# A change to a kernel

A Trainium2 kernel in raw Bass. Each change is traced through the code before it is run; then its result is given, and at the end why.

## The inputs

From the reference program:

~~~python
D_MODEL = 1024
BATCH = 1
SEQ = 256
DEPTH = 1
N_MEM = 256
SC_WIDTH = D_MODEL
SC_KERNEL = 3
CF_WIDTH = D_MODEL
CF_KERNEL = 31
XA_HEADS = 4
XA_HEAD_DIM = D_MODEL // XA_HEADS
PEER_HEADS = 8
PEER_NKEYS = 128
PEER_TOPK = 16
PEER_QDIM = 256
PEER_HALF = PEER_QDIM // 2
PEER_EXPERTS = PEER_NKEYS * PEER_NKEYS
PEER_CHUNK = 128
IN_COLS = 3 * SC_WIDTH + 2 * CF_WIDTH + 2 * D_MODEL
EPS = 1e-6
N_HEADS_A = 8
N_KV_A = 2
HEAD_DIM_A = 64
WINDOW = 128
BLOCK = 128
N_HEADS_B = 8
QK_NOPE = 64
QK_ROPE = 32
V_DIM_B = 64
Q_LORA = 256
KV_LORA = 128
ROPE_THETA = 10000.0
D_FF = 4 * D_MODEL
WIDTH_A = N_HEADS_A * HEAD_DIM_A
WIDTH_B = N_HEADS_B * V_DIM_B
KV_WIDTH_A = N_KV_A * HEAD_DIM_A
Q_HEAD_B = QK_NOPE + QK_ROPE
KV_HEAD_B = QK_NOPE + V_DIM_B
SPLITS = (D_MODEL, D_MODEL, WIDTH_A, KV_WIDTH_A, KV_WIDTH_A, Q_LORA, KV_LORA, QK_ROPE)
D_IN = int(sum(SPLITS))
SPLIT_IDX = tuple(int(i) for i in np.cumsum(SPLITS)[:-1])
_drawn_inputs = setup_inputs
def setup_inputs(seed=0):
    out = dict(first_inputs(seed))
    for name, value in second_inputs(seed + 1).items():
        if name != "x":
            out[name + "_2"] = value
    return out
def setup_inputs(seed=0):
    import zlib
    import numpy as np
    out = dict(_drawn_inputs(seed))
    spreads = {}
    factors = {'cf_b_pw1': 2.769,
     'cf_ln_g': 2.745,
     'cf_ln_b': 2.704,
     'norm_xa_g': 5.932,
     'norm_mem_g': 4.809,
     'q_a_norm_2': 7.439,
     'kv_a_norm_2': 4.657,
     'post_norm_mix_2': 3.743,
     'pre_norm_mlp_2': 12.825,
     'post_norm_mlp_2': 16.539,
     'sinks_2': 5.993}
    for name, (base, spread) in spreads.items():
        noise = np.random.default_rng([zlib.crc32(name.encode()), seed]).standard_normal(out[name].shape)
        drawn = base * np.exp(spread * noise) if base else spread * noise
        out[name] = __import__('jax').numpy.asarray(drawn.astype(out[name].dtype))
    for name, factor in factors.items():
        out[name] = (out[name] * factor).astype(out[name].dtype)
    return out
~~~

## The kernel

This version passes the check below. Parts that the changes do not touch are left out, as marked.

~~~python
from contextlib import ExitStack
import concourse.bass as bass
from concourse import mybir
F32, F32R, BF16 = mybir.dt.float32, mybir.dt.float32r, mybir.dt.bfloat16
I32, U32 = mybir.dt.int32, mybir.dt.uint32
ALU = mybir.AluOpType
ACT = mybir.ActivationFunctionType
AX = mybir.AxisListType.X
P = 128
SEQ = 256
D = 1024
DT = D // P
NC = SEQ // P
EPS = 1e-6
SCK, CFK = 3, 31
XH, XHD = 4, 256
PH, NKEYS, TOPK = 8, 128, 16
HA, HDA, KVA = 8, 64, 2
# ... lines 19 to 24 stand in the diff
PAIRS = PH // 2
SEEN = 3 * P
# ... lines 27 to 61 left out
def plan():
    p, split = [], {}
    def add(weight, blocks, name, per, engine, first=0):
        for n, b in enumerate(blocks):
            p.append((weight, b, [(name, first + n * per + j) for j in range(per)], engine))
    def other(name, n, engine, first=0):
        p.append((None, 0, [(name, first + i) for i in range(n)], engine))
# ... lines 69 to 85 left out
    for b in range(PH):
        add("w_peer_q", [b], "pq", 2, "act", 2 * b)
        if b == 0:
            other("hscore", 1, "act")
        if b == 1:
            other("hscore", 2 * NC - 1, "act", 1)
# ... lines 92 to 103 stand in the diff
        if i >= 3:
            other(("apv", "bpv")[(i - 3) // HA], 1, "dve", (i - 3) % HA)
        if i == 0:
            add("w_in_2", [9], "qa", 2, "act", 2)
# ... lines 108 to 117 left out
                split[gate_tile(t + 1)] = "w_in_2", t // 2
                p.append(("w_in_2", t // 2, [gate_tile(t)], "act"))
# ... lines 120 to 137 left out
LOAD_OF.update((tile, LOAD_AT[key]) for tile, key in SECOND_OF.items())
# ... lines 139 to 210 left out
def two_blocks(nc, T):
    ctx = ExitStack()
    with ctx:
        def sem(name):
            return ctx.enter_context(nc.semaphore(name))
        def sb(name, words, dt=F32):
            return ctx.enter_context(nc.sbuf_tensor(name, [P, words], dt))
        W = DT * SEQ
# ... lines 219 to 227 left out
        rstd = sb("rstd", SEQ)
        root_buf = sb("root_buf", SEQ)
        root_col = sb("root_col", NC)
        rstd_col = sb("rstd_col", NC)
        eps = sb("eps", 1)
        pos_row = sb("pos_row", SEQ)
        eps_squared = sb("eps_squared", 1)
        eps_cubed_root = sb("eps_cubed_root", 1)
# ... lines 236 to 241 stand in the diff
        sin_t = sb("sin_t", SEQ)
        cos_t = sb("cos_t", SEQ)
        turns = sb("turns", SEQ)
        probs = sb("probs", 2 * U2)
# ... lines 246 to 249 left out
        row_sum = sb("row_sum", 2 * NC)
        sink_e = sb("sink_e", 2 * NC)
        row_all = sb("row_all", 2 * NC)
        row_inv = sb("row_inv", 2 * NC)
        def shared(*tensors):
# ... lines 255 to 261 stand in the diff
        w_lo = sb("w_lo", RING * SLOT, F32R)
        x_hi_b, x_lo_b = sb("x_hi_b", W, F32R), sb("x_lo_b", W, F32R)
# ... lines 264 to 279 left out
        k_mem, v_mem, q_x, o_x, mem_raw = cf_in[:, 0:W], cx_in[:, 0:NC * D], c_buf, sig, cf_acc
# ... lines 281 to 289 left out
        def h_piece(c, k):
            return squares[:, c * D + k * P:c * D + (k + 1) * P]
# ... lines 292 to 300 left out
        (gate_a, gate_b, q_a, k_a, v_a, c_q, c_kv, k_r, q_b, k_b, alibi, v_b, o_a) = shared(
# ... lines 302 to 304 left out
            ("v_b", NC * HB * VHB, F32), ("o_a", 4 * SEQ, F32))
        lora_squares, seen_t = h_norm[:, 0:2 * U2], h_norm[:, 2 * U2:]
        def seen(buf, u):
# ... lines 308 to 313 stand in the diff
        x_hi.append(hid_hi)
        x_lo.append(hid_lo)
        psum = [ctx.enter_context(nc.psum_tensor(f"bank{i}", [P, 512], F32)) for i in range(8)]
# ... lines 317 to 320 left out
        H_STAT, X_STAT = psum[5], psum[6]
# ... lines 322 to 327 left out
        def k_of(name, lo=0, hi=None):
# ... lines 329 to 331 left out
        ident = k_of("ident")
        def ct(buf, i, width=SEQ):
            return buf[:, i * width:(i + 1) * width]
        def acc(name, i, width=SEQ):
            return ACC[TILE_AT[name, i] % 4][:, 0:width]
# ... lines 337 to 361 left out
        acc_ready = sem("acc_ready")
        acc_freed = {"act": sem("acc_freed_by_act"), "dve": sem("acc_freed_by_dve")}
# ... lines 364 to 407 left out
        y_added = sem("y_added")
        x_squared = sem("x_squared")
# ... lines 410 to 415 stand in the diff
        lora_normed = sem("lora_normed")
        inverse_ready = sem("inverse_ready")
# ... lines 418 to 425 left out
        def wait_drained(eng, name, i):
            engine, n = FREE_ORDER[TILE_AT[name, i]]
            eng.wait_ge(acc_freed[engine], n)
        def wait_tile(eng, name, i):
            eng.wait_ge(acc_ready, TILE_AT[name, i] + 1)
# ... lines 431 to 433 left out
        def wait_halves_free(eng, i):
            if i >= RING and LOADS[i - RING][0] == "w_down_2":
                eng.wait_ge(down_done, LOADS[i - RING][1] + 1)
            elif i >= RING and i - RING not in WHOLE and i - RING not in PLAIN:
                eng.wait_ge(acc_ready, LAST_TILE[i - RING] + 1)
            elif i - RING in WHOLE:
                eng.wait_ge(acc_ready, max(LAST_TILE[OCCUPANT[at]] for at in slots_of(i)[1:] if at < SLOTS - 2) + 1)
# ... lines 441 to 445 left out
        def whole(i):
# ... lines 447 to 458 left out
        def _(sp):
# ... lines 460 to 463 left out
            def load(i):
                name, b = LOADS[i]
                if i - RING in PLAIN:
                    sp.wait_ge(acc_ready, LAST_TILE[i - RING] + 1)
# ... lines 468 to 470 left out
                elif i - RING in WHOLE:
                    sp.wait_ge(acc_ready, LAST_TILE[OCCUPANT[slots_of(i)[0]]] + 1)
                sp.dma_start(ring(raw, i), T[name][b]).then_inc(raw_landed[i % RING], 16)
            def load_whole(i):
                name, b = LOADS[i]
                n, at = i - WHOLE[0], WHOLE_SLOT[i]
                if WHOLE_USE[i] > 1:
                    sp.wait_ge(acc_ready, LAST_TILE[WHOLE[at]] + 1)
# ... lines 479 to 482 left out
                sp.dma_start(whole(i), T[name][b]).then_inc(whole_landed[at], 16)
            sp.dma_start(vec[:], T["vecs"]).then_inc(vec_landed, 16)
            sp.dma_start(ident, T["consts"][:, 0:P]).then_inc(ident_landed, 16)
# ... lines 486 to 491 left out
            sp.dma_start(pos_i, T["positions_2"].to_broadcast([P, SEQ])).then_inc(pos_landed, 16)
# ... lines 493 to 496 left out
            for n in range(RING, PH):
                user = ("q", 7) if n < RING + 2 else ("xo", 3) if n < PH - 1 else ("xo", 5)
                sp.wait_ge(acc_ready, TILE_AT[user] + 1)
# ... lines 500 to 506 left out
            for i in range(WHOLE.stop, len(LOADS)):
                if i == LOAD_OF["up", 0]:
                    sp.wait_ge(acc_ready, TILE_AT["oa", 0] + 1)
                    sp.dma_start(gain_row[:, 0:D], T["post_gain"].to_broadcast([P, D])).then_inc(gain_landed, 16)
# ... lines 511 to 516 left out
            sp.wait_ge(out_stored, 2 * NC * 16)
        @block.gpsimd
        def _(pool):
# ... lines 520 to 525 stand in the diff
            g.memset(eps[:], EPS).then_inc(filled, 1)
            g.memset(eps_cubed_root[:], EPS ** 1.5).then_inc(filled, 1)
# ... lines 528 to 537 left out
            def gathers(head, stage_at, ks=range(TOPK), first=False):
                for k in ks:
                    if first:
                        if k >= ROWS_EARLY and LATE_PLACES[k - ROWS_EARLY] in QUERY_HOMES:
                            n = QUERY_HOMES.index(LATE_PLACES[k - ROWS_EARLY])
                            pool.wait_ge(acc_ready, LAST_TILE[QUERIES[n]] + 1)
# ... lines 544 to 563 left out
            for u in range(XH, XH + HA):
# ... lines 565 to 569 left out
                pool.wait_ge(alibi_scaled, u - XH + 1)
# ... lines 571 to 573 left out
        def _(pe):
            tile = [0]
            def open_tile(name, i):
                t = tile[0]
                assert TILE_AT[name, i] == t, (name, i, t)
                if t >= 4:
                    engine, n = FREE_ORDER[t - 4]
                    pe.wait_ge(acc_freed[engine], n)
                tile[0] += 1
                return ACC[t % 4]
# ... lines 584 to 588 left out
            def whole_slot(name, b):
                i = LOAD_AT[name, b]
                pe.wait_ge(whole_landed[WHOLE_SLOT[i]], 16 * WHOLE_USE[i])
                return whole(i)
            def linear_whole(name, which, wname, b, cols, lo=0, rows=P):
                w = whole_slot(wname, b)
                for j, i in enumerate(which):
                    out = open_tile(name, i)
                    for k in range(DT):
                        at = k * cols + lo + j * P
                        pe.wait_ge(h_ready, DT + k + 1)
                        mm = nc.tensor.matmul(by_chunk(out[0:rows, 0:SEQ]), w[:, at:at + rows], h_tile(k),
                                              start=(k == 0), stop=(k == DT - 1))
                    mm.then_inc(acc_ready, 1)
# ... lines 603 to 745 left out
            def sum_values(u):
# ... lines 747 to 750 left out
                if kind == "a":
                    r = slice(HDA * (h % 2), HDA * (h % 2) + HDA)
                    values, row, at, width = v_a, P, (h // 4) * HDA, HDA
                else:
                    r = slice(NOPE * (h % 2), NOPE * (h % 2) + NOPE)
                    values, row, at, width = v_b, HB * VHB, h * VHB, VHB
# ... lines 757 to 813 left out
            def key_scores(name, i, c, first, n):
# ... lines 815 to 820 left out
                mm.then_inc(*((acc_ready, 1) if name != "hscore" or i else (first_scored, 1)))
# ... lines 822 to 837 left out
            first_query(out, 0, 1).then_inc(acc_ready, 1)
# ... lines 839 to 842 left out
            first_query(out, 1, 1).then_inc(acc_ready, 2)
# ... lines 844 to 846 left out
            for n in range(4):
# ... lines 848 to 852 left out
                mm.then_inc(acc_ready, 1)
# ... lines 854 to 864 left out
            def add_rows(c, j, ks=range(TOPK), first=False, last=False):
                for k in ks:
                    pe.wait_ge(diag_ready, j * TOPK + (k + 1))
                    for t in range(DT):
                        mm = nc.tensor.matmul(ct(Y_ACC[c][t // 4], t % 4, P),
                                              expert_rows(k)[:, D + t * P:D + (t + 1) * P], ct(diag, k % DIAGS, P),
                                              start=first and k == 0 and t % 4 == 0, stop=last and k == TOPK - 1 and t % 4 == 3)
                        if last and k == TOPK - 1 and t == DT // 2 - 1:
# ... lines 873 to 879 stand in the diff
                                          start=(k == 0), stop=(k == DT - 1))
                mm.then_inc(x_stat, 1)
                for k in range(DT):
                    mm = nc.tensor.matmul(X_STAT[:, 0:P], mean_d[:], h_piece(c, k), start=(k == 0), stop=(k == DT - 1))
                mm.then_inc(x_stat, 1)
# ... lines 885 to 897 left out
            with pe.Fori(PH, 2 * PH - 1) as j:
                add_rows(1, j)
# ... lines 900 to 906 stand in the diff
                    pe.wait_ge(lora_squared, first + k + 1)
                    mm = nc.tensor.matmul(out[:, 0:SEQ], mean_d[:], ct(lora_squares, first + k),
                                          start=(k == 0), stop=(k == kt - 1))
                mm.then_inc(acc_ready, 1)
            def latent_keys():
                w = whole_slot("w_kv_b_2", 0)
                pe.wait_ge(lora_normed, 1)
                for heads in range(HB // 2):
                    out = open_tile("kn", heads)
                    nc.tensor.matmul(out[:, 0:SEQ], ct(w, heads, 2 * NOPE), c_kv[:],
                                     start=True, stop=True).then_inc(acc_ready, 1)
            def latent_values():
                w = whole_slot("w_kv_b_2", 0)
                for c in range(NC):
                    out = open_tile("vb", c)
                    nc.tensor.matmul(out[:, 0:HB * VHB], c_kv[:, c * P:(c + 1) * P], w[:, HB * NOPE:HB * KVHB],
                                     start=True, stop=True).then_inc(acc_ready, 1)
            def latent_queries(heads):
                w = whole_slot("w_q_b_2", 0)
                for h in heads:
# ... lines 927 to 932 left out
                    mm.then_inc(acc_ready, 1)
            def beside_attention(i):
# ... lines 935 to 943 left out
                    latent_queries(range(HB // 2, HB))
                    wait_drained(pe, "kn", HB // 2 - 1)
# ... lines 946 to 965 stand in the diff
                    if i == 0:
                        wait_drained(pe, "qa", 0)
# ... lines 968 to 1002 left out
            def x_by_token():
                pe.wait_ge(residual_added, DT)
                for n in range(4):
# ... lines 1006 to 1009 left out
                    mm.then_inc(acc_ready, 1)
# ... lines 1011 to 1025 left out
        def _(act):
# ... lines 1027 to 1041 left out
            def split_all(x, ready, src, at=0):
                for k in range(SPLITS[x][0]):
                    split_hi(x, k, ready, ct(src, at + k))
# ... lines 1045 to 1076 left out
            def drain(name, i, out, func=ACT.Copy, width=SEQ, bias=None, rows=slice(0, P), **more):
                ahead(name, i)
                wait_tile(act, name, i)
                if bias is not None:
                    more["bias"] = bias
                s.activation(out, acc(name, i, width)[rows, :], func, **more).then_inc(acc_freed["act"], 1)
# ... lines 1083 to 1098 left out
            def exponents(u):
                kind, h = UNITS[u]
                act.wait_ge(s_front, u + 1)
                for c in range(NC):
# ... lines 1103 to 1106 left out
                    if kind == "a":
                        s.activation(sink_e[:, at:at + 1], v("sinks_2", h), ACT.Exp,
                                     bias=neg_max[:, at:at + 1]).then_inc(s_sink, 1)
# ... lines 1110 to 1161 left out
            for i in range(8):
                normed_tile("ln_var")(i)
                s.activation(ct(cf_acc, i), ct(sig, i), ACT.Sigmoid, bias=v("cf_ln_b", i)).then_inc(ln_sig, 1)
# ... lines 1165 to 1183 left out
            split_all("o", drained_tile("xpv", lambda k: k // 2), o_x)
            s.activation(sink_e[:, 0:1], eps[:, 0:1], ACT.Sqrt)
            for i in range(8):
                ahead("xo", i)
                square_tile("peer", i, drained_tile("xo"), x_res)
                s.activation(ct(h_norm, i), ct(x_res, i), ACT.Copy, scale=v("norm_peer_g", i)).then_inc(peer_scaled, 1)
# ... lines 1190 to 1194 left out
            def drain_queries(*which):
                for b in which:
                    for i in (2 * b, 2 * b + 1):
                        drain("pq", i, ct(q_peer, i % 8))
            def drain_head_scores(h, c):
                drain("hscore", NC * h + c, ct(scores, 2 * c * PAIRS + h, 256), width=256, scale=rstd_col[:, c:c + 1])
            def drain_scores(pair, c):
                drain("score", NC * pair + c, ct(scores, c * PAIRS + pair, 512), width=512, scale=rstd_col[:, c:c + 1])
# ... lines 1203 to 1206 left out
            first_query(0).then_inc(acc_freed["act"], 1)
            act.wait_ge(inverted, BY_TOKEN.index("peer") + 1)
            act.wait_ge(first_scored, 1)
            s.activation(ct(scores, 0), acc("hscore", 0), ACT.Copy, scale=rstd_col[:, 0:1]).then_inc(first_score_out, 1)
            first_query(1).then_inc(acc_freed["act"], 2)
# ... lines 1212 to 1214 left out
            for i in range(4):
                drain("htok", i, h_tok[:, i * 512:(i + 1) * 512], width=512, scale=rstd_col[:, i // 2:i // 2 + 1])
# ... lines 1217 to 1222 left out
            def head(g_, side, groups=QUARTERS, which=slice(None)):
                for q, (lo, hi) in [*enumerate(groups)][which]:
                    act.wait_ge(dotted, g_ * TOPK + hi)
                    s.activation(gel[:, lo:hi], pre[:, side * TOPK + lo:side * TOPK + hi], ACT.Gelu).then_inc(gelu_done, 1)
                    act.wait_ge(weight_ready, g_ * (TOPK // GROUP) + (q + 1))
                    for k in range(lo, hi):
                        act.wait_ge(rows_free, g_ * TOPK + (k + 1))
                        s.activation(ct(diag, k % DIAGS, P), ident, ACT.Copy,
                                     scale=weight[:, side * TOPK + k:side * TOPK + k + 1]).then_inc(diag_ready, 1)
            def square_x(c):
                for half in range(2):
# ... lines 1234 to 1247 stand in the diff
            exp_gates(1)
            head(1, 1, which=slice(0, 1))
# ... lines 1250 to 1263 left out
            s.activation(sin_t[QHB:QWB, :], sin_t[NOPE:QHB, :], ACT.Sin).then_inc(rope_ready, 1)
            s.activation(cos_t[NOPE:QHB, :], cos_t[NOPE:QHB, :], ACT.Sin).then_inc(rope_ready, 1)
# ... lines 1266 to 1269 left out
                head(p * 2 + 1, 1)
            head(NC * PH - 2, 0, which=slice(0, 1))
# ... lines 1272 to 1284 stand in the diff
            def root_of_lora(name, kt):
                wait_tile(act, name, 0)
# ... lines 1287 to 1294 stand in the diff
            root_of_lora("kv_square", 1)
            wait_tile(act, "ka", 0)
            for kv in range(KVA):
                for half in range(2):
                    ins = s.activation(ct(k_a, kv)[half * HDA:(half + 1) * HDA, :],
                                       acc("ka", 0)[kv * HDA:(kv + 1) * HDA, :], ACT.Copy)
# ... lines 1301 to 1311 stand in the diff
                        drain("qa", n, ct(q_a, n))
                elif i == 2:
                    for c in range(NC):
                        drain("vb", c, ct(v_b, c, HB * VHB), width=HB * VHB)
                elif i in (3, 4):
                    for h in range(HB // 2 * (i - 3), HB // 2 * (i - 2)):
                        wait_tile(act, "qb", h)
                        s.activation(ct(q_b, h)[0:QWB, :], acc("qb", h)[0:QWB, :], ACT.Copy).then_inc(acc_freed["act"], 1)
                    if i == 4:
                        act.wait_ge(turned, 1)
                        for h in range(HB):
                            s.activation(ct(k_b, h)[NOPE:QHB, :], k_r[NOPE:QHB, :], ACT.Copy).then_inc(rope_ready, 1)
                for t in GATE_TILES.get(i, ()):
                    name, n = gate_tile(t)
                    drain(name, n, ct((gate_a, gate_b)[t // DT], n))
                if i == 13:
                    split_all("oa", drained_tile("apv", lambda k: 2 * k + 1), o_a)
# ... lines 1329 to 1346 left out
            split_all("ob", drained_tile("bpv", lambda k: 2 * k + 1), o_b)
# ... lines 1348 to 1356 left out
            for i in range(8):
                drain("wo", i, ct(h_norm, i))
# ... lines 1359 to 1366 left out
            s.activation(up_eps[:], STAT[:, 0:NC], ACT.Square, scale=EPS ** 0.5, bias=eps_cubed_root[:, 0:1]).then_inc(rooted, 1)
            for f in range(2 * FH):
# ... lines 1369 to 1372 left out
                s.activation(ct(hid_hi, f % FH), ct(hid, f % 4), ACT.Copy).then_inc(x_hi_ready, 1)
                for n in range(4 if f == 5 else 0):
                    drain("xtok", n, ct(x_tok, n, 512), width=512)
            act.wait_ge(acc_freed["act"], FREE_ORDER[TILE_AT["xtok", 3]][1])
            act.wait_ge(rooted, len(ROOTS))
            for c in range(NC):
# ... lines 1379 to 1382 left out
                s.activation(half_col[:, c:c + 1], sum_col[:, 2 * c:2 * c + 1], ACT.Identity, bias=up_eps[:, c:c + 1],
                             scale=1.0 / D).then_inc(half_scaled, 1)
# ... lines 1385 to 1392 left out
        def _(dve):
            w_ = nc.vector
            def link(ins, s=None):
                dve.wait_ge(*done(ins, dve_step if s is None else s))
# ... lines 1397 to 1414 left out
            def norm(name, src, gain, dst, by=None):
                inverse = rstd_of(name, by)
# ... lines 1417 to 1421 left out
            def split_lo(x, k, src, gain=None):
                _, pair, first, reader = SPLITS[x]
                if reader is not None and k == 0:
                    dve.wait_ge(acc_ready, TILE_AT[reader] + 1)
                dve.wait_ge(x_hi_ready, split_count(x, k))
                out, hi = ct(x_lo[pair], first + k), ct(x_hi[pair], first + k).bitcast(F32)
                if gain is None:
                    ins = w_.tensor_tensor(out, src, hi, ALU.subtract)
                else:
                    ins = w_.scalar_tensor_tensor(out=out, in0=src, scalar=v(gain, k), in1=hi,
                                                  op0=ALU.mult, op1=ALU.subtract)
                ins.then_inc(x_lo_ready, 1)
            def split_all(x, src):
                for k in range(SPLITS[x][0]):
                    split_lo(x, k, ct(src, k))
# ... lines 1437 to 1552 left out
            for i in range(8):
# ... lines 1554 to 1556 left out
                dve.wait_ge(*freed(w_.scalar_tensor_tensor(out=ct(gate_cf, i), in0=acc("pw", i), scalar=v("cf_b_pw2", i),
# ... lines 1558 to 1583 left out
            def softmax_memory():
                for i in range(XH + 3):
# ... lines 1586 to 1591 left out
                    if 1 <= i <= XH:
                        u = i - 1
                        both = slice(NC * (u % 2), NC * (u % 2) + NC)
                        dve.wait_ge(s_exp, NC * (u + 1))
                        link(w_.reciprocal(row_inv[:, both], row_sum[:, both]))
# ... lines 1597 to 1602 stand in the diff
                kind, h = UNITS[u]
                both = slice(NC * (u % 2), NC * (u % 2) + NC)
# ... lines 1605 to 1608 left out
                if kind == "a":
                    dve.wait_ge(alibi_ready, u - XH + 1)
                    scale, bias = HDA ** -0.5, seen(alibi, u)
                else:
                    scale, bias = QHB ** -0.5, k_of("causal")
# ... lines 1614 to 1622 left out
            def inverse_sums(u):
# ... lines 1624 to 1627 left out
                if kind == "a":
                    dve.wait_ge(s_sink, NC * (u - XH + 1))
                    link(w_.tensor_tensor(row_all[:, both], row_sum[:, both], sink_e[:, both], ALU.add))
                    total = row_all
                w_.reciprocal(row_inv[:, both], total[:, both]).then_inc(inverse_ready, 1)
            def take_values(u):
                kind, h = UNITS[u]
                name = PV_TILES[kind]
                wait_tile(dve, name, h)
                r = slice(HDA * (h % 2), HDA * (h % 2) + HDA)
# ... lines 1638 to 1644 stand in the diff
            def top16(rows, step):
                calls = (lambda x, w, ov, oi: w_.max(out=ov[:, 0:8], in_=x),
# ... lines 1647 to 1789 left out
            def rope_angles():
                link(w_.tensor_copy(pos_row[:], pos_i))
                link(w_.tensor_copy(pos_col[:], pos_ci[:]))
                for c in range(NC):
                    keys = (c + 1) * P
# ... lines 1795 to 1818 left out
            def products(g_, c, side, pieces=(), last=False, choose_at=None):
                pieces = iter(pieces)
                def weigh(q, lo, hi):
                    dve.wait_ge(gelu_done, g_ * (TOPK // GROUP) + (q + 1))
                    w_.tensor_tensor(weight[:, side * TOPK + lo:side * TOPK + hi], gel[:, lo:hi],
                                     gates[:, bass.ds(g_ * TOPK + lo, hi - lo)], ALU.mult).then_inc(weight_ready, 1)
# ... lines 1825 to 1855 left out
            def spread_gains():
                final, mix = v("final_norm_g", 0, DT), v("pre_norm_mix_2", 0, DT)
# ... lines 1858 to 1869 stand in the diff
            def scale_residual(c, inverse):
                for k in range(DT):
                    tok = scale_piece(c, k, inverse)
                return tok
            def norm_first_chunk():
                dve.wait_ge(x_rooted, 2)
                for part in range(2):
# ... lines 1877 to 1883 stand in the diff
                    scale_piece(0, k, rstd)
                    yield
# ... lines 1886 to 1892 left out
            dve.wait_ge(acc_ready, TILE_AT["score", NC * PAIRS - 1] + 1)
# ... lines 1894 to 1898 left out
                pair(p, 1)
            take_y(0)
# ... lines 1901 to 1911 stand in the diff
                link(w_.tensor_tensor(turns[r, :], tile[swapped, :], sin_t[swapped, :], ALU.mult))
                link(w_.tensor_tensor(tile[r, :], tile[r, :], cos_t[r, :], ALU.mult))
# ... lines 1914 to 1922 left out
            def beside_attention(i):
# ... lines 1924 to 1933 left out
                        rotate("qb", h, ct(q_b, h))
                if i == 13:
# ... lines 1936 to 1943 stand in the diff
            for i in range(HA + HB + 3):
                u = XH + i
# ... lines 1946 to 1961 left out
            for i in range(8):
                wait_tile(dve, "ob", i)
                dve.wait_ge(gates_open, 3 + i // 4)
                dve.wait_ge(*freed(w_.tensor_tensor(ct(gate_b, i), acc("ob", i), ct(gate_b, i), ALU.mult)))
# ... lines 1966 to 1999 left out
            for f in range(2 * FH):
# ... lines 2001 to 2003 left out
                dve.wait_ge(*freed(w_.tensor_scalar(turns[:], acc("up", f), 0.0, None, ALU.max)))
# ... lines 2005 to 2026 left out
def host_tiles(w, cols, rows=None):
    import numpy as np
    k, n = w.shape
    rows = rows or k
    return np.ascontiguousarray(w.reshape(k // rows, rows // P, P, n // cols, cols).transpose(3, 0, 2, 1, 4)
                                .reshape(n // cols * (k // rows), P, rows // P * cols))
# ... lines 2033 to 2045 left out
def kernel(**inputs):
# ... lines 2047 to 2050 left out
    one = {name: x[0] for name, x in a.items() if x.ndim > 1}
    arrays = {
# ... lines 2053 to 2069 left out
    arrays["vecs"] = np.ascontiguousarray(np.concatenate(columns, axis=1))
    for name, cols, rows in (("w_in", 256, D), ("w_kv", 256, D), ("sc_w_out", 256, D), ("cf_w_pw2", 256, D),
                             ("w_mix_out", 256, D), ("w_q", 256, D), ("w_xo", 256, D), ("w_peer_q", 256, D),
                             ("w_o_a_2", 512, 512), ("w_o_b_2", 512, 512), ("w_out_2", 256, D), ("w_up_2", 256, D),
# ... lines 2074 to 2083 stand in the diff
    arrays["w_kv_b_2"] = host_tiles(np.concatenate([heads[:, :, :NOPE].reshape(P, -1), heads[:, :, NOPE:].reshape(P, -1)], axis=1), HB * KVHB)
    nc = bacc.Bacc("TRN2", target_bir_lowering=False, num_devices=1)
    T = {name: nc.dram_tensor(name + "_dram", x.shape, mybir.dt.from_np(x.dtype), kind="ExternalInput").ap()
         for name, x in arrays.items()}
# ... lines 2088 to 2091 left out
~~~

## The check

Each version is built for the chip and then run in the instruction-level simulator with its race detector on. The run must end, and the outputs must be finite and agree with the reference within bounds. A version can fail by a data race, a semaphore race, a deadlock, NaN or inf, wrong values, a read of memory that it has not written, or a refusal by the build. The simulator fills memory that was never written with NaN and refuses most reads of bytes that still belong to an earlier tile.

## Change 1, to the kernel above

~~~diff
--- before.py
+++ after.py
@@ -19,6 +19,7 @@
 HB, NOPE, ROPE = 8, 64, 32
 QHB, KVHB = NOPE + ROPE, 128
 QWB, VHB = NOPE + 2 * ROPE, KVHB - NOPE
+TAIL = KVA * HDA + 2 * ROPE
 FF = 4096
 RING, SLOT = 3, 2048
 LEAD = 2
@@ -92,12 +93,15 @@
             other("htok", 4, "act")
         for n in SCORES_BEHIND.get(b, ()):
             other("score", 1, "act", n)
-    p.append(("w_in_2_tail", 0, [("ckv", 0), ("kr", 0)], "act"))
+    p.append(("w_in_2", 10, [("ckv", 0)], "act"))
     add("w_in_2", [11], "cq", 2, "act")
     other("kv_square", 1, "act")
-    p.append(("w_in_2", 10, [("ka", 0), ("va", 0), ("va", 1)], "act"))
+    other("ka", 1, "act")
+    split["ka", 0] = "w_in_2", 10
+    p.append(("w_in_2_tail", 0, [("va", 0), ("va", 1)], "act"))
     other("q_square", 1, "act")
     add("w_in_2", [8], "qa", 2, "act")
+    other("kr", 1, "act")
     split["vb", NC - 1] = "w_kv_b_2", 0
     split["qb", HB - 1] = "w_q_b_2", 0
     for i in range(HA + HB + 3):
@@ -236,6 +240,7 @@
         up_eps = sb("up_eps", NC)
         gain_h = sb("gain_h", DT)
         gain_square = sb("gain_square", DT)
+        stat_cols = sb("stat_cols", 2 * DT)
         pos_ci = sb("pos_ci", NC, I32)
         pos_col = sb("pos_col", NC)
         dist = sb("dist", SEEN)
@@ -255,7 +260,7 @@
             with ExitStack() as scope:
                 return [scope.enter_context(nc.sbuf_tensor(name, [P, words], dt)) for name, words, dt in tensors]
         K2 = 2 * TOPK
-        sb("row_pad", 48 + P)
+        sb("row_pad", 48 + P - 2 * DT)
         (rows_late,) = shared(("rows_late", ROWS_LATE * 2 * D, F32))
         raw = sb("raw", RING * SLOT)
         w_hi = sb("w_hi", RING * SLOT, F32R)
@@ -308,6 +313,7 @@
             return buf[:, (u % 2) * U2:(u % 2) * U2 + SEEN]
         SEEN_BY = (slice(0, P), slice(P, SEEN))
         o_b = q_a
+        kr_tok = o_a[:, 0:NC * 2 * ROPE]
         gain_row, x_tok, y_gained = probs, h_norm, squares
         sum_col, half_col, y_root, y_rstd = row_max, neg_max, row_sum, row_inv
         (hid_hi, hid_lo, hid) = shared(("hid_hi", FH * SEQ, F32R), ("hid_lo", FH * SEQ, F32R), ("hid", 4 * SEQ, F32))
@@ -410,6 +416,9 @@
         gains_spread = sem("gains_spread")
         x_stat = sem("x_stat")
         x_rooted = sem("x_rooted")
+        cols_filled = sem("cols_filled")
+        token_inverted = sem("token_inverted")
+        token_spread = sem("token_spread")
         h_ready = sem("h_ready")
         residual_scaled = sem("residual_scaled")
         lora_squared = sem("lora_squared")
@@ -520,6 +529,7 @@
             g = nc.gpsimd
             g.memset(mean_d[:], 1.0 / D).then_inc(filled, 1)
             g.memset(zeros[:], 0.0).then_inc(filled, 1)
+            g.memset(stat_cols[:], 1.0 / D).then_inc(cols_filled, 1)
             g.memset(cf_in[:].rearrange("p (t s) -> p t s", t=DT)[:, :, 0:CFK - 1], 0.0).then_inc(filled, 1)
             g.memset(cx_in[:].rearrange("p (t s) -> p t s", t=DT)[:, :, 0:SCK - 1], 0.0).then_inc(filled, 1)
             g.memset(eps_squared[:], EPS * EPS).then_inc(filled, 1)
@@ -873,7 +883,7 @@
                             mm.then_inc(y_ready, 1)
                     mm.then_inc(y_ready if last and k == TOPK - 1 else rows_free, 1)
             def x_stats(c):
-                pe.wait_ge(gains_spread, DT)
+                pe.wait_ge(gains_spread, DT + 1)
                 for k in range(DT):
                     pe.wait_ge(x_squared, 2 * c + 1 + k // 4)
                     mm = nc.tensor.matmul(H_STAT[:, 0:P], ct(square_gains, k, P), h_piece(c, k),
@@ -900,7 +910,15 @@
             x_stats(0)
             add_rows(1, 2 * PH - 1, last=True)
             pe.wait_ge(x_rooted, 2)
-            x_stats(1)
+            pe.wait_ge(gains_spread, DT + 1)
+            for k in range(DT):
+                pe.wait_ge(x_squared, 3 + k // 4)
+                mm = nc.tensor.matmul(H_STAT[:, 0:2], h_piece(1, k), ct(stat_cols, k, 2), start=(k == 0), stop=(k == DT - 1))
+            mm.then_inc(x_stat, 1)
+            for n in range(2):
+                pe.wait_ge(token_inverted, n + 1)
+                nc.tensor.matmul((X_STAT, H_STAT)[n][:, n * P:(n + 1) * P], rstd_col[:, n:n + 1].to_broadcast([P, P]), ident,
+                                 start=True, stop=True).then_inc(token_spread, 1)
             def lora_stat(name, kt, first):
                 out = open_tile(name, 0)
                 for k in range(kt):
@@ -946,20 +964,24 @@
                 for t in GATE_TILES.get(i, ()):
                     name, n = gate_tile(t)
                     linear_whole(name, [n], "w_in_2", t // 2, 256, lo=(t % 2) * P)
-            linear_whole("ckv", range(1), "w_in_2_tail", 0, P + 2 * ROPE)
-            linear_whole("kr", range(1), "w_in_2_tail", 0, P + 2 * ROPE, lo=P, rows=2 * ROPE)
+            linear_whole("ckv", range(1), "w_in_2", 10, 256)
             linear_whole("cq", range(2), "w_in_2", 11, 256)
             lora_stat("kv_square", 1, 0)
-            linear_whole("ka", range(1), "w_in_2", 10, 256)
-            w = whole_slot("w_in_2", 10)
+            linear_whole("ka", range(1), "w_in_2", 10, 256, lo=P)
+            w = whole_slot("w_in_2_tail", 0)
             for c in range(NC):
                 out = open_tile("va", c)
                 for k in range(DT):
-                    mm = nc.tensor.matmul(out[:, 0:P], h_piece(c, k), w[:, k * 256 + P:(k + 1) * 256],
+                    mm = nc.tensor.matmul(out[:, 0:TAIL], h_piece(c, k), ct(w, k, TAIL),
                                           start=(k == 0), stop=(k == DT - 1))
                 mm.then_inc(acc_ready, 1)
             lora_stat("q_square", 2, 1)
             linear_whole("qa", range(2), "w_in_2", 8, 256)
+            wait_drained(pe, "va", NC - 1)
+            out = open_tile("kr", 0)
+            for c in range(NC):
+                mm = nc.tensor.transpose(out[0:2 * ROPE, c * P:(c + 1) * P], ct(kr_tok, c, 2 * ROPE), ident)
+            mm.then_inc(acc_ready, 1)
             for i in range(HA + HB + 3):
                 u = XH + i
                 if i < HA + HB:
@@ -1234,14 +1256,17 @@
                     act.wait_ge(y_added, 2 * c + half + 1)
                     s.activation(squares[:, c * D + half * 512:c * D + (half + 1) * 512].rearrange("p (t s) -> p t s", t=4),
                                  x_half(c, half), ACT.Square).then_inc(x_squared, 1)
-            def root_of_h(c):
-                act.wait_ge(x_stat, 2 * c + 1)
-                if c:
-                    act.wait_ge(residual_scaled, DT)
+            def root_rows():
+                act.wait_ge(x_stat, 1)
                 s.activation(pos_row[:, 0:P], H_STAT[:, 0:P], ACT.Sqrt, bias=eps_squared[:, 0:1]).then_inc(x_rooted, 1)
-            def root_of_x(c):
-                act.wait_ge(x_stat, 2 * c + 2)
+                act.wait_ge(x_stat, 2)
                 s.activation(pos_row[:, P:2 * P], X_STAT[:, 0:P], ACT.Sqrt, bias=eps[:, 0:1]).then_inc(x_rooted, 1)
+            def root_columns():
+                act.wait_ge(x_stat, 3)
+                for n, bias in enumerate((eps_squared, eps)):
+                    s.activation(root_col[:, n:n + 1], H_STAT[:, n:n + 1], ACT.Sqrt, bias=bias[:, 0:1]).then_inc(x_rooted, 1)
+                act.wait_ge(token_spread, 2)
+                s.activation(pos_row[:, P:2 * P], H_STAT[:, P:2 * P], ACT.Copy).then_inc(x_rooted, 1)
             head(0, 0, which=slice(0, 1))
             drain_queries(PH - 3)
             head(0, 0, which=slice(1, 4))
@@ -1272,13 +1297,11 @@
             square_x(0)
             head(NC * PH - 2, 0, which=slice(1, 4))
             head(NC * PH - 1, 1, LAST_GROUPS, which=slice(0, 1))
-            root_of_h(0)
-            root_of_x(0)
+            root_rows()
             head(NC * PH - 1, 1, LAST_GROUPS, which=slice(1, len(LAST_GROUPS)))
             s.activation(sink_e[:, 0:1], eps[:, 0:1], ACT.Sqrt)
             square_x(1)
-            root_of_h(1)
-            root_of_x(1)
+            root_columns()
             def square_lora(name, n, first, latent):
                 wait_drained(act, name, n)
                 s.activation(ct(lora_squares, first + n), ct(latent, n), ACT.Square).then_inc(lora_squared, 1)
@@ -1287,8 +1310,6 @@
                 s.activation(root_buf[:], acc(name, 0), ACT.Sqrt, bias=eps[:, 0:1], scale=float(DT // kt)).then_inc(acc_freed["act"], 1)
             drain("ckv", 0, c_kv[:])
             square_lora("ckv", 0, 0, c_kv)
-            wait_tile(act, "kr", 0)
-            s.activation(k_r[NOPE:QWB, :], acc("kr", 0)[0:2 * ROPE, :], ACT.Copy).then_inc(acc_freed["act"], 1)
             for i in range(2):
                 drain("cq", i, ct(c_q, i))
                 square_lora("cq", i, 1, c_q)
@@ -1301,11 +1322,15 @@
                     if kv == KVA - 1 and half == 1:
                         ins.then_inc(acc_freed["act"], 1)
             for i in range(NC):
-                drain("va", i, v_a[:, i * P:(i + 1) * P], width=P)
+                wait_tile(act, "va", i)
+                s.activation(ct(kr_tok, i, 2 * ROPE), acc("va", i)[:, P:TAIL], ACT.Copy)
+                s.activation(ct(v_a, i, P), acc("va", i)[:, 0:P], ACT.Copy).then_inc(acc_freed["act"], 1)
             act.wait_ge(lora_normed, 1)
             root_of_lora("q_square", 2)
             for i in range(2):
                 drain("qa", i, ct(q_a, i))
+            wait_tile(act, "kr", 0)
+            s.activation(k_r[NOPE:QWB, :], acc("kr", 0)[0:2 * ROPE, :], ACT.Copy).then_inc(acc_freed["act"], 1)
             def beside_attention(i):
                 if i == 0:
                     for n in range(2, 4):
@@ -1597,6 +1622,9 @@
                         p_u = ct(probs, u % 2, U2).rearrange("p (c s) -> p c s", c=NC)
                         link(w_.tensor_tensor(p_u, p_u, row_inv[:, both].unsqueeze(2).to_broadcast([P, NC, SEQ]), ALU.mult), p_ready)
                     if i >= 3:
+                        if i == XH + 1:
+                            for k in range(DT // 2):
+                                split_lo("o", k, ct(o_x, k))
                         wait_tile(dve, "xpv", i - 3)
                         freed(w_.tensor_copy(ct(o_x, i - 3, 2 * SEQ), acc("xpv", i - 3, 2 * SEQ)))
             def front(u):
@@ -1638,7 +1666,8 @@
                 freed(w_.tensor_copy(ct((o_a, o_b)[kind == "b"], h // 2)[r, :], acc(name, h)[r, :]))
             softmax_memory()
             wait_drained(dve, "xpv", XH - 1)
-            split_all("o", o_x)
+            for k in range(DT // 2, DT):
+                split_lo("o", k, ct(o_x, k))
             residual("xo", "peer")
             dve.wait_ge(rooted, ROOTS.index("peer") + 1)
             w_.reciprocal(rstd_col[:], root_col[:]).then_inc(inverted, 1)
@@ -1858,12 +1887,14 @@
                 link(w_.tensor_tensor(gain_h[:], final, mix, ALU.mult))
                 link(w_.tensor_tensor(gain_square[:], final, final, ALU.mult))
                 link(w_.tensor_scalar(gain_square[:], gain_square[:], EPS, 1.0 / D, ALU.add, ALU.mult))
+                dve.wait_ge(cols_filled, 1)
+                w_.tensor_copy(stat_cols[:].rearrange("p (k n) -> p n k", n=2)[:, 0, :], gain_square[:]).then_inc(gains_spread, 1)
                 for k in range(DT):
                     w_.tensor_scalar(ct(square_gains, k, P), zeros[:], gain_square[:, k:k + 1], None,
                                      ALU.add).then_inc(gains_spread, 1)
-            def h_of(c, k):
+            def h_of(c, k, inverse):
                 w_.scalar_tensor_tensor(out=h_piece(c, k), in0=x_piece(c, k), scalar=gain_h[:, k:k + 1],
-                                        in1=rstd[:, 0:P], op0=ALU.mult, op1=ALU.mult).then_inc(h_ready, 1)
+                                        in1=inverse[:, 0:P], op0=ALU.mult, op1=ALU.mult).then_inc(h_ready, 1)
             def scale_piece(c, k, inverse):
                 return done(w_.scalar_tensor_tensor(out=x_piece(c, k), in0=x_piece(c, k), scalar=v("final_norm_g", k),
                                                     in1=inverse[:, P:2 * P], op0=ALU.mult, op1=ALU.mult), residual_scaled)
@@ -1877,7 +1908,7 @@
                     link(w_.reciprocal(ct(rstd, part, P), ct(pos_row, part, P)))
                     yield
                 for k in range(DT):
-                    h_of(0, k)
+                    h_of(0, k, rstd)
                     yield
                 for k in range(DT):
                     dve.wait_ge(h_ready, k + 1)
@@ -1901,11 +1932,12 @@
             products(NC * PH - 2, 1, 0, finish(NC * PAIRS - 1))
             products(NC * PH - 1, 1, 1, norm_first_chunk(), last=True)
             take_y(1)
-            dve.wait_ge(x_rooted, 3)
-            link(w_.reciprocal(rstd[:, 0:P], pos_row[:, 0:P]))
-            dve.wait_ge(x_stat, 4)
+            for n in range(2):
+                dve.wait_ge(x_rooted, n + 3)
+                w_.reciprocal(rstd_col[:, n:n + 1], root_col[:, n:n + 1]).then_inc(token_inverted, 1)
+            dve.wait_ge(token_spread, 1)
             for k in range(DT):
-                h_of(1, k)
+                h_of(1, k, X_STAT)
             def rotate(name, i, tile):
                 swapped = slice(QHB, QWB)
                 wait_drained(dve, name, i)
@@ -1936,8 +1968,7 @@
                     wait_drained(dve, "apv", HA - 1)
                     split_all("oa", o_a)
                 elif i == 15:
-                    dve.wait_ge(x_rooted, 4)
-                    link(w_.reciprocal(pos_row[:, P:2 * P], pos_row[:, P:2 * P]))
+                    dve.wait_ge(x_rooted, 5)
                     dve.wait_ge(*scale_residual(1, pos_row))
                 elif i in (16, 17):
                     subtract_to(LOAD_OF["oa", 0] + i - 16)
@@ -2074,10 +2105,12 @@
                              ("w_down_2", D, 2 * P)):
         arrays[name] = host_tiles(one[name], cols, rows)
     whole = one["w_in_2"].shape[1] // 256 * 256
-    arrays["w_in_2"] = host_tiles(one["w_in_2"][:, :whole], 256)
     swapped = (np.arange(ROPE) + ROPE // 2) % ROPE
-    tail = one["w_in_2"][:, whole:]
-    arrays["w_in_2_tail"] = host_tiles(np.concatenate([tail, tail[:, P + swapped]], axis=1), P + 2 * ROPE)
+    fused, tail = one["w_in_2"].copy(), one["w_in_2"][:, whole:]
+    keys, values = fused[:, 10 * 256:10 * 256 + P].copy(), fused[:, 10 * 256 + P:11 * 256].copy()
+    fused[:, 10 * 256:11 * 256] = np.concatenate([tail[:, :P], keys], axis=1)
+    arrays["w_in_2"] = host_tiles(fused[:, :whole], 256)
+    arrays["w_in_2_tail"] = host_tiles(np.concatenate([values, tail[:, P:], tail[:, P + swapped]], axis=1), TAIL)
     heads = one["w_q_b_2"].reshape(2 * P, HB, QHB)
     arrays["w_q_b_2"] = host_tiles(np.concatenate([heads, heads[:, :, NOPE + swapped]], axis=2).reshape(2 * P, HB * QWB), HB * QWB)
     heads = one["w_kv_b_2"].reshape(P, HB, KVHB)
~~~

### Trace

1. Hunks in order.
- `TAIL` = 2·64 + 64 = 192.
- plan: `ckv` and `ka` share block 10; `va` uses the tail; `kr` moves behind `qa` 0, 1.
- New `stat_cols` (16 words); `row_pad` shrinks by 16.
- `kr_tok` aliases `o_a[:, 0:128]`.
- Semaphores `cols_filled`, `token_inverted`, `token_spread`.
- Pool memsets `stat_cols`.
- PE: `x_stats` waits `gains_spread` 9; chunk 1 stats go to `H_STAT[:, 0:2]`; two spreading matmuls into `X_STAT[:, 0:128]` and `H_STAT[:, 128:256]`.
- PE: `va` 192 wide, `kr` by transpose.
- ACT: `root_rows`, `root_columns`; split `va` drain; `kr` drain moved.
- DVE: `split_lo("o", 0..3)` moves inside `softmax_memory`; rest after.
- DVE: copy into `stat_cols`; `h_of` takes `inverse`; column reciprocals; i == 15 waits `x_rooted` 5.
- Host: reshuffled `w_in_2` and tail.

2. Space: +16 −16 words in SBUF, net zero. Tail stays 8 × 192 words, as P + 2·ROPE was 192 before.

3. `stat_cols`. Pool writes 1/D everywhere, incrementing `cols_filled`. DVE waits 1, after the `link` on `gain_square`, then writes n = 0 of "(k n)", the even columns. `gains_spread` now has 1 + 8 = 9 increments, all from DVE, and PE waits for 9. Tile k = columns 2k, 2k+1 = (gain_square[k], 1/D). The result [128 tokens, 2] holds the h statistic and the x statistic, matching biases `eps_squared`, `eps`. Consistent.

4. PSUM banks 5 and 6. PE keeps `pe.wait_ge(x_rooted, 2)` before writing `H_STAT[:, 0:2]`, so both `root_rows` reads are complete. `x_stat` reaches 3. ACT: waits 3, root of column 0 (`x_rooted` 3), root of column 1 (`x_rooted` 4). DVE: reciprocal n after `x_rooted` n + 3. PE n = 0 waits `token_inverted` 1, writes bank 6, which nobody reads then. PE n = 1 waits `token_inverted` 2, which implies `x_rooted` 4, so ACT has left bank 5. ACT reads bank 5 after `token_spread` 2; DVE reads bank 6 after `token_spread` 1. Does PE's n = 0 read of `rstd_col[:, 0]` meet DVE's write of column 1? Different words. The matmul computes out[m, t] = rstd[t], the row layout `h_of` needs. `h_of` has one PSUM tensor input, legal for DVE. A step-0 free dimension on the stationary operand: the Trainium skill does not say; an open build risk.

5. Removed waits. `act.wait_ge(residual_scaled, DT)` guarded `pos_row[:, 0:P]`, which chunk 1 no longer writes. The new write to `pos_row[:, P:2P]` follows `token_spread` 2, hence DVE's second reciprocal, which is later than the linked reciprocal that read `pos_row` in `norm_first_chunk`. `dve.wait_ge(x_stat, 4)` kept `h_of(1, k)` from overwriting `squares` under PE reads; `token_spread` 1 comes from a matmul after the stat matmuls, and the Trainium skill, "TensorE: Matmul & The Clock Gate", states matmuls complete in program order. Covered. `rstd_col`'s earlier readers on ACT (the "peer" drains) precede `root_columns` on ACT, whose increments gate the DVE write; `root_col`'s earlier reader, DVE's reciprocal for "peer", is covered by ACT's wait on `inverted`. `x_rooted` total 5 matches the wait at i == 15. Later users of banks 5 and 6 lie in omitted lines.

6. Tile order. plan: ckv, cq0, cq1, kv_square, ka, va0, va1, q_square, qa0, qa1, kr. PE and ACT code follow the same order. With ckv = t, `kr` = t + 10 opens after tile t + 6 = va1 is freed; `wait_drained(pe, "va", 1)` is the same count. No cycle: ACT drains va before needing `kr`. The `kr_tok` copy carries no increment of its own; the next ACT instruction does, and ACT's queue is strict FIFO per the Trainium skill, "PSUM — Partial Sum Buffer". Transpose: input [128, 64] fp32, output [64, 128] at partitions 0..63, rows rope then swapped rope, as before. `o_a` is later written by `take_values`, behind `apv` tiles that follow the transpose on PE. How `split` entries form `LAST_TILE` is left out.

7. Host. Block 10 was keys | values; it becomes ckv | keys, read with lo = 0 and lo = P. Tail: values (128), kr (32), swapped kr (32); `acc("va")[:, P:TAIL]` is the 64 rope columns. `tail` is a view of the unmodified original. Correct.

8. Moved `split_lo("o", k)`. XH = 4, loop i = 0..6. Copies: i = 3 writes `o_x` tiles 0, 1 (xpv 0, width 512); i = 4 tiles 2, 3 (xpv 1); i = 5 xpv 2; i = 6 xpv 3. The new block runs at i = 5 for k = 0..3, reading tiles 0..3. Are those writes ordered? `split_lo` waits `x_hi_ready`, incremented by ACT's `split_hi`, which waits `drained_tile("xpv", k // 2)`, so the DVE copy completed. For k = 2, 3 ACT needs xpv 1 freed, done at i = 4. The read side closes.

9. Deadlock on ACT? ACT's `split_all("o", ...)` stands at line 1184, after its whole preceding section, which includes the exponentials of the four memory heads. At i = 5 DVE has passed `dve.wait_ge(s_exp, 8)` at i = 4, so every exponential is done. If ACT has other work before `split_all` that needs DVE past i = 5, such as draining transposed probabilities for head 3: those need `p_ready` of u = 3, given at i = 4. Lines 1165 to 1183 are left out.

10. Write side of the moved block. It writes `ct(x_lo[pair], first + k)`. With a `reader`, k = 0 waits `acc_ready` ≥ that tile + 1; a reader of an earlier split precedes the xpv tiles on PE, so the wait is satisfiable. `SPLITS["o"]` is not printed. ACT's `split_hi` already wrote the paired `x_hi` tile as soon as xpv k // 2 drained in the passing code, so the pair is free at that point for the hi half; the lo half has the same readers by the `split_lo` text.

11. PE progress at i = 5. xpv 2 and xpv 3 open after tiles four back are freed. DVE stalls in `split_lo` only on ACT's k = 0..3, which depend on no xpv tile later than xpv 1. The following `xo` tiles need all eight lo pieces, the last four supplied after `wait_drained(dve, "xpv", 3)`. The `x_lo_ready` order k = 0..7 is unchanged.

12. `h_ready`: the `va` matmuls read `h_piece(1, k)` after `ckv` waited DT + k + 1 up to 16. `kr` drain is now later: DVE's `rotate` begins with `wait_drained(dve, name, i)`, recomputed from the plan. The call site is left out; a call placed before the q normalisation would wait for `kr`, whose drain follows `root_of_lora("q_square")` and the `qa` drains, which need only `lora_normed` 1. If the `kr` rotate stood before the kv normalisation, ACT's `act.wait_ge(lora_normed, 1)` would close a cycle; that order is not printed.

13. Weighing. No printed line gives a certain fault. The riskiest new access is PE's write to `H_STAT[:, 128:256]` beside ACT's column reads, closed by `pe.wait_ge(token_inverted, n + 1)` at n = 1. Residual risks: the broadcast stationary operand, the increment-less `kr_tok` copy, later reuse of banks 5 and 6 against the final ACT copy and `h_of` reads, and the unseen `kr` rotate position. The forecast is a pass.

Verdict before the run: it passes the check (chance of passing: 62 in 100).

### Result

The version passed the check.

## Why change 1 passed

A near version failed with a data race:

~~~text
PsumBankConflict: PSUM bank conflict (core 0): DVE READ(bank6) and the earlier PE WRITE(bank6) both use PSUM bank 6, partitions 0-31, and nothing orders them: the earlier instruction is PE instruction #4978 and engine DVE is only synchronized with PE instructions through #4977.
Prior Instruction I-5766 :  PE Matmult wait:S[token_inverted]>=2 out=[dt.float32@bank6_set+128:[[512, 128], [1, 128]]] in=[dt.float32@const_set:[[913, 128], [1, 128]], dt.float32@rstd_col_set+1:[[2, 128], [0, 128]]] start_tensor_calc=True stop_tensor_calc=True tile_size=(128, 128) tile_position=(0, 0)  update:S[token_spread]++1
[cut]
~~~

From that version to this one (the hunks that bear on the fault; 9 others are left out):

~~~diff
--- before.py
+++ after.py
@@ -913,5 +918,5 @@
             for n in range(2):
                 pe.wait_ge(token_inverted, n + 1)
-                nc.tensor.matmul(ct(X_STAT, n, P), rstd_col[:, n:n + 1].to_broadcast([P, P]), ident,
+                nc.tensor.matmul((X_STAT, H_STAT)[n][:, n * P:(n + 1) * P], rstd_col[:, n:n + 1].to_broadcast([P, P]), ident,
                                  start=True, stop=True).then_inc(token_spread, 1)
             def lora_stat(name, kt, first):
@@ -1258,5 +1267,5 @@
                     s.activation(root_col[:, n:n + 1], H_STAT[:, n:n + 1], ACT.Sqrt, bias=bias[:, 0:1]).then_inc(x_rooted, 1)
                 act.wait_ge(token_spread, 2)
-                s.activation(pos_row[:, P:2 * P], X_STAT[:, P:2 * P], ACT.Copy).then_inc(x_rooted, 1)
+                s.activation(pos_row[:, P:2 * P], H_STAT[:, P:2 * P], ACT.Copy).then_inc(x_rooted, 1)
             head(0, 0, which=slice(0, 1))
             drain_queries(PH - 3)
~~~

The narrowest place is the pair of spreading matmuls behind `pe.wait_ge(token_inverted, n + 1)`. DVE starts `h_of(1, k, X_STAT)` after `dve.wait_ge(token_spread, 1)`, which covers only the n = 0 matmul; the n = 1 matmul can still be in flight. The near version wrote both to `ct(X_STAT, n, P)`. Its message shows the PE matmul waiting on `token_inverted>=2`, writing `bank6_set+128`, against a DVE read of bank 6, with DVE synchronized only through #4977 and the write at #4978. The DVE read is cut from the message; it is likely `h_of`, reading columns 0 to 127 while PE wrote 128 to 255.

The rule comes from the Trainium skill, "PSUM — Partial Sum Buffer": two engines collide in one bank × quadrant even at different addresses. The message agrees.

The passing line `(X_STAT, H_STAT)[n][:, n * P:(n + 1) * P]` sends n = 1 to `psum[5]`, so DVE's `psum[6]` gets only one of the two spreading writes, covered by `token_spread` 1. In bank 5, `token_inverted` 2 follows `x_rooted` 4, so both ACT reads of `H_STAT` that fill `root_col` are complete, and ACT's copy from `H_STAT[:, P:2 * P]` waits `token_spread` 2. A run on the chip: not run.

The trace in hindsight. Step 4 decided it: each spreading matmul has its own bank, DVE reads bank 6 after `token_spread` 1, ACT bank 5 after 2. It never asked outright whether n = 1 could overlap DVE's bank 6 reads; step 13 ranked the ACT side riskiest, while the near version broke on the DVE side. Steps 5, 6, 9, 10 and 12 rested on left-out lines; step 10 inferred the lo half's readers without `SPLITS`. The pass settles, for build and simulator only, the broadcast stationary operand, the `kr_tok` copy without increment, later reuse of banks 5 and 6, and the `kr` rotate position.

To carry over. When a change adds several matmuls that increment one semaphore and a reader waits for only the first count, check that the later matmuls write a different PSUM bank or quadrant from the one being read, or wait until that read is complete; disjoint columns of the same bank and quadrant do not separate two engines.
